# A change to a kernel

A Trainium2 kernel in raw Bass for eight cores. Each change is traced through the code before it is run; then its result is given, and at the end why.

## The inputs

From the reference program:

~~~python
D_MODEL = 1024
BATCH = 8
SEQ = 2048
DEPTH = 4
DEC_BATCH = 32
DEC_SEQ = 64
PAST_LEN = 1024
CHUNK = 64
HEAD_DIM = 64
N_HEADS = 8
KV_HEADS = 2
GROUP = N_HEADS // KV_HEADS
WINDOW = 128
WIN_CHUNKS = WINDOW // CHUNK
ATTN_WIDTH = N_HEADS * HEAD_DIM
KV_WIDTH = KV_HEADS * HEAD_DIM
CONV_DIM = 256
CONV_W = 3
MEM_HEADS = 4
MEM_WIDTH = MEM_HEADS * HEAD_DIM
N_MEM = 256
MIX_WIDTH = ATTN_WIDTH + CONV_DIM + MEM_WIDTH
SPLIT_IDX = [ATTN_WIDTH, ATTN_WIDTH + KV_WIDTH, ATTN_WIDTH + 2 * KV_WIDTH,
             ATTN_WIDTH + 2 * KV_WIDTH + CONV_DIM, ATTN_WIDTH + 2 * KV_WIDTH + 2 * CONV_DIM,
             ATTN_WIDTH + 2 * KV_WIDTH + 3 * CONV_DIM]
IN_WIDTH = ATTN_WIDTH + 2 * KV_WIDTH + 3 * CONV_DIM + MEM_WIDTH
D_FF = ((8 * D_MODEL // 3 + 255) // 256) * 256
EPS = 1e-6
ATTN_SCALE = HEAD_DIM ** -0.5
NEG = -1e30
kernel_name = "hymba_swa_sink_shortconv_memxattn_stream"
def setup_inputs(seed: int = 0) -> dict:
    key = jax.random.key(seed)
    ks = jax.random.split(key, 24)
    f32 = jnp.float32
    nrm = lambda k, shape, scale: jax.random.normal(k, shape, f32) * scale
    gain = lambda k, shape: 1.0 + 0.05 * jax.random.normal(k, shape, f32)
    win_rows = min(WINDOW, PAST_LEN)
    return {
        "x_prompt": nrm(ks[0], (BATCH, SEQ, D_MODEL), 1.0),
        "x_sample": nrm(ks[1], (DEC_BATCH, DEC_SEQ, D_MODEL), 1.0),
        "mem_prompt": nrm(ks[2], (BATCH, N_MEM, D_MODEL), 1.0),
        "cache_win_k": nrm(ks[3], (DEPTH, DEC_BATCH, win_rows, KV_HEADS, HEAD_DIM), 1.0),
        "cache_win_v": nrm(ks[4], (DEPTH, DEC_BATCH, win_rows, KV_HEADS, HEAD_DIM), 1.0),
        "cache_conv": nrm(ks[5], (DEPTH, DEC_BATCH, CONV_W - 1, CONV_DIM), 1.0),
        "cache_mem_k": nrm(ks[6], (DEPTH, DEC_BATCH, N_MEM, MEM_HEADS, HEAD_DIM), 1.0),
        "cache_mem_v": nrm(ks[7], (DEPTH, DEC_BATCH, N_MEM, MEM_HEADS, HEAD_DIM), 1.0),
        "attn_norm_g": gain(ks[8], (DEPTH, D_MODEL)),
        "w_in": nrm(ks[9], (DEPTH, D_MODEL, IN_WIDTH), D_MODEL ** -0.5),
        "q_norm_g": gain(ks[10], (DEPTH, HEAD_DIM)),
        "k_norm_g": gain(ks[11], (DEPTH, HEAD_DIM)),
        "sinks": nrm(ks[12], (DEPTH, N_HEADS), 0.5),
        "conv_w": nrm(ks[13], (DEPTH, CONV_W, CONV_DIM), CONV_W ** -0.5),
        "mem_norm_g": gain(ks[14], (DEPTH, D_MODEL)),
        "w_mem_kv": nrm(ks[15], (DEPTH, D_MODEL, 2 * MEM_WIDTH), D_MODEL ** -0.5),
        "mq_norm_g": gain(ks[16], (DEPTH, HEAD_DIM)),
        "mk_norm_g": gain(ks[17], (DEPTH, HEAD_DIM)),
        "out_norm_g": gain(ks[18], (DEPTH, MIX_WIDTH)),
        "w_out": nrm(ks[19], (DEPTH, MIX_WIDTH, D_MODEL), MIX_WIDTH ** -0.5),
        "ffn_norm_g": gain(ks[20], (DEPTH, D_MODEL)),
        "w_gate_up": nrm(ks[21], (DEPTH, D_MODEL, 2 * D_FF), D_MODEL ** -0.5),
        "w_down": nrm(ks[22], (DEPTH, D_FF, D_MODEL), D_FF ** -0.5),
    }
~~~

## The kernel

This version passes the check below. Parts that the changes do not touch are left out, as marked.

~~~python
import numpy as np
from contextlib import ExitStack
import concourse.bass as bass
import concourse.mybir as mybir
from concourse.bass_utils import run_bass_kernel_spmd
F32 = mybir.dt.float32
BF16 = mybir.dt.bfloat16
AF = mybir.ActivationFunctionType
ALU = mybir.AluOpType
DEPTH = 4
D = 1024
NCORES = 8
NG = 4
T = 576
TP = 512
# ... lines 16 to 21 left out
ORDER = [(2 * h + i, l) for h in range(2) for l in range(DEPTH) for i in range(2)]
NS = len(ORDER)
LAST = NS - 1
XBUF = [[0, 1, 2, 3], [4, 5, 6, 7], [8, 9, 0, 1], [2, 3, 4, 5]]
ITEMS = ["w0", "m0", "w1", "w2", "w3", "ws", "m1", "ms"]
NI = len(ITEMS)
# ... lines 28 to 43 left out
    def mark(self, *key):
        self.n += self.by
        self.value[key] = self.n
        return self.sem, self.by
    def at(self, *key):
        return self.sem, self.value.get(key, 0)
# ... lines 50 to 52 left out
    def wait_ge(self, sem, value):
        if self.e is not None and self.seen.get(sem.name, 0) < value:
            self.seen[sem.name] = value
            self.e.wait_ge(sem, value)
class Nothing:
    def then_inc(self, sem, by):
        return self
    def wait_ge(self, sem, value):
        return self
    def matmul(self, *a, **k):
        return self
    def activation(self, **k):
        return self
    def tensor_tensor(self, **k):
        return self
# ... lines 68 to 73 left out
    def memset(self, *a):
        return self
# ... lines 76 to 79 left out
def build_program():
    nc = bass.Bass("TRN2", target_bir_lowering=False)
    L = DEPTH
# ... lines 83 to 86 left out
    xT_in = din("xT", [NG, 4, 128, 2 * T])
# ... lines 88 to 96 left out
    yT = dout("yT", [NG, 4, 128, 2 * T])
# ... lines 98 to 105 left out
    tiles = [("in", 0, t) for t in (0, 4, 5, 1, 2, 6)] + [("mem", 0, 7), ("mem", 0, 8), ("in", 0, 3)]
# ... lines 107 to 118 left out
    with ExitStack() as es:
        def sb(name, shape, dt):
            return es.enter_context(nc.sbuf_tensor(name, shape, dt))
        def signal(name, by=1):
            return Signal(es.enter_context(nc.semaphore(name)), by)
        xp = [sb("x%d" % i, [128, 2, T], F32) for i in range(10)]
        xa = sb("xa", [128, 8, T], BF16)
        mx = sb("mx", [128, 8, T], BF16)
        uq = sb("uq", [128, 8, T], BF16)
        kf = sb("kf", [128, T], F32)
        kh = sb("kh", [128, T], BF16)
# ... lines 130 to 133 left out
        a_f = sb("a_f", [128, 4, T], F32)
        pb = sb("pb", [128, 2, T + 2], F32)
        yb = sb("yb", [128, 2, T], F32)
        psm = sb("psm", [128, 2, 4], F32)
        sq = [sb("sq%d" % i, [128, 2, T], F32) for i in range(2)]
        sqs = [sb("sqs%d" % i, [128, T], BF16) for i in range(2)]
        sqh = sb("sqh0", [128, T], BF16)
        rs = [sb("rs%d" % i, [128, T], F32) for i in range(4)]
        pT = [sb("pT%d" % i, [128, 2, 512], BF16) for i in range(4)]
        pTs = [sb("pTs%d" % i, [128, 512], BF16) for i in range(2)]
        den = [sb("den%d" % i, [128, 512], F32) for i in range(2)]
# ... lines 145 to 152 left out
        esink = sb("esink", [128, L * 4], F32)
# ... lines 154 to 158 left out
        wb = [sb("w%d" % i, [128, 2048], BF16) for i in range(NW)]
        mrstd = sb("mrstd", [128, 256], F32)
        act = sb("act", [128, NJ, T], BF16)
        xs = [xa[:].rearrange("p a t -> p (a t)").bitcast(F32)[:, 2 * T * i:2 * T * i + 2 * T].rearrange("p (a t) -> p a t", a=2)
              for i in range(2)]
        ps = [es.enter_context(nc.psum_tensor("ps%d" % i, [128, 1024], F32)) for i in range(4)]
        mm_in, mm_hn, mm_sc, mm_pv = signal("mm_in"), signal("mm_hn"), signal("mm_sc"), signal("mm_pv")
        mm_ns, mm_out, mm_up, mm_dn, mm_mem = signal("mm_ns"), signal("mm_out"), signal("mm_up"), signal("mm_dn"), signal("mm_mem")
        a_uq, a_sqh, a_ln, a_rs, a_v = signal("a_uq"), signal("a_sqh"), signal("a_ln"), signal("a_rs"), signal("a_v")
        a_sq, a_exp, a_dln, a_den, a_silu = signal("a_sq"), signal("a_exp"), signal("a_dln"), signal("a_den"), signal("a_silu")
        a_mem, a_sink, a_cb, a_lift = signal("a_mem"), signal("a_sink"), signal("a_cb"), signal("a_lift")
# ... lines 170 to 176 stand in the diff
        ld_mvc = [signal("ld_mvc%d" % i, 16) for i in range(4)]
        ld_m = [signal("ld_m%d" % i, 16) for i in range(4)]
        st_g, st_p = [signal("st_g%d" % i, 16) for i in range(4)], [signal("st_p%d" % i, 16) for i in range(2)]
        st_y, st_m, st_d = [signal("st_y%d" % i, 16) for i in range(4)], [signal("st_m%d" % i, 16) for i in range(4)], signal("st_d", 16)
# ... lines 181 to 187 stand in the diff
        def gcol(l, j, n=1):
            return gtab[:, l * GL + j: l * GL + j + n]
        def xc(g, c):
            return xp[XBUF[g][c // 2]][:, c % 2, :]
        def xpair(g, i):
            return xp[XBUF[g][i]]
        def mc(c):
            return xp[8 + c // 4][:, c // 2 % 2, 256 * (c % 2):256 * (c % 2) + 256]
        def mpair(i):
            return xp[8 + i // 2][:, i % 2, 0:512]
        def u2(u, n=H):
            return halves(ps[u][:], n)
        def vones(i, h):
            return vall[:, i, h:h + 2, :].rearrange("p b n -> p (b n)")
        def memn(l):
            if l == 0:
                return [act[:, c, 0:256] for c in range(8)]
            w = wb[place["memn", l] % NW]
            return [w[:, 256 * c:256 * c + 256] for c in range(8)]
        mst = [den[i // 2][:, 256 * (i % 2):256 * (i % 2) + 256] for i in range(4)]
        mrs = [pT[i][:].rearrange("p a b -> p (a b)").bitcast(F32)[:, 0:256] for i in range(2)]
        def x_ready(s, i):
            g, l = ORDER[s]
            return ld_x[XBUF[g][i]].at(g) if l == 0 else v_x.at("dn", s - 2, 2 * i + 1, 1)
        def place_of(k, h=None):
            item, lo = ITEMS[k], slice(0, 128) if h is None else slice(64 * h, 64 * h + 64)
            if item == "ms":
                return pb[lo, :, TP:T]
            if item[0] == "m":
                return pb[lo, int(item[1]), 0:TP]
            return a_f[lo, :, TP:T] if item == "ws" else a_f[lo, :, 128 * int(item[1]):128 * int(item[1]) + 128]
        def raw_values(k, h):
            item = ITEMS[k]
            n = {"ms": 128, "ws": 256}.get(item, 512)
            v = ps[3][64 * h:64 * h + 64, 512 * h:512 * h + n]
            if item == "ms":
                return v.rearrange("p (c t) -> p c t", c=2)
            return v if item[0] == "m" else v.rearrange("p (a t) -> p a t", a=4)
        def emptied(n):
            kind, a, *b = tiles[n]
            if kind == "in":
                return mm_in.at(a, {0: "q1", 1: "q3", 2: "v", 6: "m1", 4: "cc1", 5: "cx1", 3: "cb1"}[b[0]])
            if kind == "out":
                return mm_out.at(a, 2 * b[0] + 1, 1) if a == LAST else mm_out.at(a, 2 * b[0] + 1)
            if kind == "up":
                return mm_up.at(a, b[0], 1)
# ... lines 234 to 236 left out
        def tensor_program(e):
            w = Waits(e)
            free = {}
            def tile(*key, k=8):
                n = place[key]
                width = WD.shape[-1] if key[0] == "dn" else 2048
                w.wait_ge(*ld_w[n % NW].at(n))
                return wb[n % NW][:, 0:width].rearrange("p (k n) -> p k n", k=k)
            def bank(u):
                for b in (u, (u, 0), (u, 1)):
                    if b in free:
                        for sem, value in free[b] if isinstance(free[b], list) else [free[b]]:
                            w.wait_ge(sem, value)
            def half_product(u, b, wv, co, src, si, chunk=None):
                for kc in range(8):
                    if chunk is not None:
                        w.wait_ge(*chunk(kc))
                    m = e.matmul(ps[u][:, 512 * b:512 * b + H], wv[:, kc, co:co + 128], src[:, kc, H * si:H * si + H], start=kc == 0,
# ... lines 255 to 259 left out
            def sums(u, ones, src, sem, by, first=True, last=True):
                for si in range(2):
                    m = e.matmul(ps[u][:, 512 * si:512 * si + H], ones[:], src[:, H * si:H * si + H], start=first, stop=last)
                m.then_inc(sem, by)
            def inputs(s):
                g, l = ORDER[s]
                cols = {"q0": (0, 0), "q1": (0, 128), "q2": (1, 0), "q3": (1, 128), "k": (2, 0), "v": (2, 128), "m0": (6, 0),
                        "m1": (6, 128), "cc0": (4, 0), "cc1": (4, 128), "cx0": (5, 0), "cx1": (5, 128), "cb0": (3, 0), "cb1": (3, 128)}
                for name in INPUTS:
# ... lines 269 to 285 left out
                    if name == "v":
                        for tt in range(5):
                            t0 = 128 * tt if tt < 4 else 448
                            o = ps[u][:, 128 * tt:128 * tt + 128]
# ... lines 290 to 298 left out
            def memory(l, ua, ub):
# ... lines 300 to 302 left out
                for c in range(2):
                    for kc in range(8):
                        w.wait_ge(*v_mem.at(l, "n", kc))
                        m = e.matmul(ps[ua][:, 512 * c:512 * c + 256], wv[:, kc, 128 * c:128 * c + 128], mn[kc], start=kc == 0, stop=kc == 7)
# ... lines 307 to 310 left out
                for kt in range(2):
                    for kc in range(8):
                        m = e.matmul(ps[ub][:, 512 * kt:512 * kt + 256], mn[kc][:, 128 * kt:128 * kt + 128], wv[:, kc, :], start=kc == 0,
# ... lines 314 to 317 left out
                for c in range(2):
                    w.wait_ge(*a_mem.at(l, "q%d" % c))
                    e.matmul(ps[ua][:, 512 * c:512 * c + 256], bd64[:], sqs[c][:, 0:256], start=True, stop=True).then_inc(
                        *mm_mem.mark(l, "s%d" % c))
                free[ua] = a_mem.at(l, "l1")
            def scores(s, k):
                g, l = ORDER[s]
                item = ITEMS[k]
# ... lines 326 to 331 left out
                w.wait_ge(*v_car.at(BEFORE[s]))
                if item[0] == "w" and item != "ws":
                    p = int(item[1])
                    qc = 128 * p
                    for kd in range(0 if 4 * g + p > 0 else 1, 2):
                        for h in range(2):
                            lo = slice(64 * h, 64 * h + 64)
                            if kd:
                                keys = kh[lo, qc:qc + 128]
                            elif p:
                                keys = kh[lo, qc - 128:qc]
                            else:
                                keys = kcar[l][lo, :]
                            m = e.matmul(ps[us[h]][:, 512 * kd:512 * kd + 512], keys, uq[lo, 0:4, qc:qc + 128], start=True, stop=True,
                                         tile_position=(64 * h, 0))
                elif item == "ws":
                    w.wait_ge(*ld_c["kcT"].at(s))
                    for kd in range(2):
                        for h in range(2):
                            lo = slice(64 * h, 64 * h + 64)
                            keys = kh[lo, 448:576] if kd else kcT[lo, :]
                            m = e.matmul(ps[us[h]][:, 256 * kd:256 * kd + 256], keys, uq[lo, 0:4, TP:T], start=True, stop=True,
                                         tile_position=(64 * h, 0))
                elif item == "ms":
                    w.wait_ge(*v_uq.at(s, "m1"))
                    w.wait_ge(*ld_c["mkcT"].at(s))
                    for c in range(2):
                        for kt in range(2):
                            for h in range(2):
                                lo = slice(64 * h, 64 * h + 64)
                                m = e.matmul(ps[us[h]][:, 128 * c + 64 * kt:128 * c + 64 * kt + 64], mkcT[lo, c, 128 * kt:128 * kt + 128],
                                             uq[lo, 4 + c, TP:T], start=True, stop=True, tile_position=(64 * h, 0))
                else:
                    c = int(item[1])
                    w.wait_ge(*v_uq.at(s, "m%d" % c))
                    w.wait_ge(*v_mem.at(l, "k%d" % c))
                    for kt in range(2):
                        for h in range(2):
                            lo = slice(64 * h, 64 * h + 64)
                            m = e.matmul(ps[us[h]][:, 512 * kt:512 * kt + 512], mkh[l][lo, c, 128 * kt:128 * kt + 128], uq[lo, 4 + c, 0:TP],
                                         start=True, stop=True, tile_position=(64 * h, 0))
                m.then_inc(*mm_sc.mark(s, k))
                free[us[0]] = a_exp.at(s, k, 0)
                free[us[1]] = a_exp.at(s, k, 1)
            def values(s, k):
                g, l = ORDER[s]
                item = ITEMS[k]
                u = 3
# ... lines 380 to 386 stand in the diff
                        for kd in range(2):
                            m = e.matmul(ps[u][:, 512 * h:512 * h + 256], vones(4 if kd else 9, h), pTs[h][:, 256 * kd:256 * kd + 256],
                                         start=kd == 0, stop=kd == 1)
                        m.then_inc(*mm_pv.mark(s, k, h))
                elif item == "ms":
                    for i in range(4):
                        w.wait_ge(*ld_mvc[i].at(s))
                    for h in range(2):
                        for c in range(2):
                            for kt in range(2):
                                m = e.matmul(ps[u][:, 512 * h + 64 * c:512 * h + 64 * c + 64], vones(26 + 2 * kt + c, h),
                                             pp[h][:, 0, 128 * c + 64 * kt:128 * c + 64 * kt + 64], start=kt == 0, stop=kt == 1)
                        m.then_inc(*mm_pv.mark(s, k, h))
                elif item[0] == "m":
                    c = int(item[1])
                    w.wait_ge(*v_mem.at(l, "v1"))
                    for h in range(2):
                        for kt in range(2):
                            m = e.matmul(ps[u][:, 512 * h:512 * h + 512], vones(10 + 4 * l + 2 * kt + c, h), pp[h][:, kt, :], start=kt == 0,
                                         stop=kt == 1)
                        m.then_inc(*mm_pv.mark(s, k, h))
# ... lines 408 to 419 stand in the diff
                for c in range(8):
                    for si in range(2):
                        for k in range(NJ):
                            if k % 11 == 0:
                                wv = tile("dn", s, c, k // 11, k=11)
                            if k == 0:
                                bank((0, si))
                            if c == 0 and si == 0:
                                w.wait_ge(*v_act.at(s, k))
                            m = e.matmul(ps[0][:, 512 * si:512 * si + H], wv[:, k % 11, :], act[:, k, H * si:H * si + H], start=k == 0,
                                         stop=k == NJ - 1)
# ... lines 431 to 435 left out
            def attention(s):
# ... lines 437 to 447 left out
                for k in range(NI):
                    if k + 1 < NI:
                        scores(s, k + 1)
                    values(s, k)
                    fill(FILL[2 + k])
                    if k == NI - 2:
# ... lines 454 to 457 left out
                        sums(1, ones512, sqs[0], *mm_ns.mark(s, "a1"), first=False)
# ... lines 459 to 488 left out
            def last_sums(si):
                w.wait_ge(*v_sqs.at(LAST, "h", si))
                bank((3, 1))
                e.matmul(ps[3][:, 512:512 + H], ones1024[:], sqs[0][:, H * si:H * si + H], start=True, stop=True).then_inc(
# ... lines 493 to 508 left out
            def xsums(s):
# ... lines 510 to 513 left out
                sums(1, ones1024, sqs[1], *mm_ns.mark(s, "x1"), first=False)
# ... lines 515 to 523 left out
            def tokens():
                for i in range(4):
                    w.wait_ge(*a_mem.at("t", i))
                    for j in range(2):
                        m = e.matmul(ps[1][:, 0:256], ones1024[:], sqs[i % 2][:, 256 * j:256 * j + 256], start=i + j == 0, stop=i + j == 4)
# ... lines 529 to 545 left out
        def scalar_program(e):
# ... lines 547 to 564 left out
            def head(s, name, before=None):
# ... lines 566 to 568 left out
                if name[0] != "c":
                    if before is not None:
                        w.wait_ge(*mm_hn.at(s, before))
# ... lines 572 to 576 left out
            def inputs(s):
                sums = [name[1:] for name in INPUTS if name[0] == "."]
                for n, name in enumerate(INPUTS):
# ... lines 580 to 583 left out
                    elif name[0] == ".":
                        head_norm(s, name[1:])
                    elif name == "k":
# ... lines 587 to 589 left out
                    elif name == "v":
                        u = bank_of["v"]
                        w.wait_ge(*mm_in.at(s, "v"))
                        if s:
                            w.wait_ge(*v_car.at(s - 1))
                        e.activation(out=vtok[:, 0:4], in_=ps[u][:, 0:512].rearrange("p (t h n) -> p t h n", t=4, h=2), func=AF.Copy)
                        e.activation(out=vtok[64:128, 4], in_=ps[u][64:128, 512:640].rearrange("p (t n) -> p t n", t=2),
                                     func=AF.Copy).then_inc(*a_v.mark(s))
                    elif name in ("cb0", "cb1"):
                        w.wait_ge(*mm_in.at(s, name))
                        e.activation(out=halves(a_f[:, int(name[2]), :]), in_=u2(bank_of[name]), func=AF.Copy).then_inc(*a_cb.mark(s, name))
                    elif name not in ("cx0", "cx1"):
# ... lines 602 to 604 left out
                    if n == H3 and s:
                        w.wait_ge(*v_add.at(s - 1, "h2"))
                        square(sq[0][:], xpair(ORDER[s - 1][0], 3)[:], s - 1, "h3")
                    if name == "cx1" and s == 0:
                        memory(0, 1, 2)
            def memory(l, ua, ub):
                for c in range(2):
                    w.wait_ge(*mm_mem.at(l, "k%d" % c))
                    if l:
                        w.wait_ge(*v_at.at(2 * l - 1, NI - 1))
                    e.activation(out=mst[c], in_=ps[ua][:, 512 * c:512 * c + 256], func=AF.Copy).then_inc(*a_mem.mark(l, "k%d" % c))
# ... lines 616 to 619 left out
                for kt in range(2):
                    w.wait_ge(*mm_mem.at(l, "v%d" % kt))
                    e.activation(out=mst[2 + kt], in_=ps[ub][:, 512 * kt:512 * kt + 256], func=AF.Copy).then_inc(*a_mem.mark(l, "v%d" % kt))
                for c in range(2):
                    w.wait_ge(*mm_mem.at(l, "s%d" % c))
                    e.activation(out=mrs[c], in_=ps[ua][:, 512 * c:512 * c + 256], func=AF.Ln, bias=EPS).then_inc(*a_mem.mark(l, "l%d" % c))
# ... lines 626 to 628 left out
            def exps(s, k):
                g, l = ORDER[s]
                item = ITEMS[k]
                w.wait_ge(*mm_sc.at(s, k))
                for h in range(2):
                    u, p = 1 + h, pT[2 * (k % 2) + h]
                    if item == "ws":
                        e.activation(out=pTs[h][:, 0:256], in_=ps[u][:, 0:256], func=AF.Exp, scale=0.125)
                        m = e.activation(out=pTs[h][64:128, 256:512], in_=ps[u][64:128, 256:512], func=AF.Exp, scale=0.125)
                    else:
                        if k > 1:
                            w.wait_ge(*mm_pv.at(s, k - 2, h))
                        if item == "ms":
                            m = e.activation(out=p[:, 0, 0:256], in_=ps[u][:, 0:256], func=AF.Exp, scale=0.125)
                        else:
                            k0 = 1 if k == 0 and g == 0 else 0
                            m = e.activation(out=p[:, k0:2, :], in_=u2(u, 512)[:, k0:2, :], func=AF.Exp, scale=0.125)
                    m.then_inc(*a_exp.mark(s, k, h))
            def weigh(s, k):
                item = ITEMS[k]
                n = {"ms": 128, "ws": 256}.get(item, 512)
                d = den[k % 2]
                if item[0] == "m":
                    if k > 1:
                        w.wait_ge(*v_at.at(s, k - 2))
                    for h in range(2):
                        w.wait_ge(*mm_pv.at(s, k, h))
                        m = e.activation(out=d[64 * h:64 * h + 64, 0:n], in_=ps[3][64 - 64 * h:128 - 64 * h, 512 * h:512 * h + n],
                                         func=AF.Ln)
                else:
                    for h in range(2):
                        w.wait_ge(*mm_pv.at(s, k, h))
                        m = e.activation(out=place_of(k, h), in_=raw_values(k, h), func=AF.Copy)
                    m.then_inc(*a_lift.mark(s, k))
                    w.wait_ge(*v_den.at(s, k))
                    m = e.activation(out=d[:, 0:n], in_=d[:, 0:n], func=AF.Ln)
                m.then_inc(*a_dln.mark(s, k))
                w.wait_ge(*a_dln.at(s, k))
                e.activation(out=d[:, 0:n], in_=d[:, 0:n], func=AF.Exp, scale=-1.0).then_inc(*a_den.mark(s, k))
            def xsquare(s, i):
                w.wait_ge(*x_ready(s, i))
                w.wait_ge(*mm_in.at(s - 1, "cb1"))
                if i > 1:
                    w.wait_ge(*v_add.at(s, "x%d" % (i - 1)))
                square(xs[1 if i == 0 else 0], xpair(ORDER[s][0], i)[:], s, "x%d" % i)
            def hsquare(s, i):
# ... lines 675 to 677 left out
                elif i == 1:
# ... lines 679 to 681 left out
                square(sq[1 if i == 0 else 0][:], xpair(ORDER[s][0], i)[:], s, "h%d" % i)
            def attention(s):
                more = s < LAST
# ... lines 685 to 690 left out
                for k in range(NI):
                    if k + 1 < NI:
                        exps(s, k + 1)
                    if k == NI - 1:
# ... lines 695 to 698 left out
                    if k == NI - 2:
                        w.wait_ge(*v_at.at(s, ITEMS.index("ws")))
                        w.wait_ge(*v_sqs.at(s, "conv"))
                        square(sq[1][:], a_f[:, 0:2, :], s, "a0")
                        w.wait_ge(*v_add.at(s - 1, "h3"))
                        square(sq[0][:], a_f[:, 2:4, :], s, "a1")
                    if SQ_FIRST:
                        weigh(s, k)
                    if k in XSQUARE and more:
                        xsquare(s + 1, XSQUARE.index(k))
                w.wait_ge(*v_at.at(s, NI - 1))
                w.wait_ge(*v_sqs.at(s, "a0"))
                square(sq[1][:], pb[:, :, 0:T], s, "mem")
                if more:
# ... lines 713 to 729 left out
            def last_norm():
# ... lines 731 to 735 left out
                for si in range(2):
                    t = slice(H * si, H * si + H)
                    for i in range(4):
                        w.wait_ge(*v_x.at("out", s, 2 * i + 1, si))
                        e.activation(out=squares4[i][:, :, t], in_=xpair(ORDER[s][0], i)[:, :, t], func=AF.Square).then_inc(
                            *a_sq.mark(s, "h%d" % i, si))
                    w.wait_ge(*mm_ns.at(s, "h", si))
                    e.activation(out=r[:, t], in_=ps[3][:, 512:512 + H], func=AF.Ln, bias=EPS).then_inc(*a_ln.mark(s, "h", si))
                    w.wait_ge(*a_ln.at(s, "h", si))
                    e.activation(out=r[:, t], in_=r[:, t], func=AF.Exp, scale=-0.5).then_inc(*a_rs.mark(s, "h", si))
            w.wait_ge(*ld_g.at())
            for l in range(L):
                m = e.activation(out=esink[:, 4 * l:4 * l + 4], in_=gcol(l, 42, 4), func=AF.Exp)
# ... lines 749 to 753 left out
            for i in range(4):
                w.wait_ge(*ld_m[i].at())
# ... lines 756 to 759 left out
            e.activation(out=mrstd[:], in_=ps[1][:, 0:256], func=AF.Ln, bias=EPS).then_inc(*a_mem.mark("tl"))
# ... lines 761 to 771 left out
        def vector_program(e):
# ... lines 773 to 778 left out
            def fold(src, o, *key):
                e.tensor_tensor(out=sqs[o][:], in0=src[:, 0, :], in1=src[:, 1, :], op=ALU.add).then_inc(*v_sqs.mark(*key))
            def gather(two, *key):
                e.tensor_tensor(out=two[1][:], in0=two[1][:], in1=two[0][:], op=ALU.add).then_inc(*v_add.mark(*key))
            def head_scale(s, name):
                l = ORDER[s][1]
# ... lines 785 to 787 left out
            def inputs(s):
                g, l = ORDER[s]
                for n, name in enumerate(INPUTS):
# ... lines 791 to 798 left out
                    elif name == "k":
# ... lines 800 to 804 left out
                    elif name == ".k":
                        keys(s)
                        hscale(s - 1, 6, 7)
                    elif name == "v":
                        u = bank_of["v"]
                        w.wait_ge(*a_v.at(s))
                        if g == NG - 1:
                            w.wait_ge(*st_g[3].at(s - 2))
                            e.tensor_copy(out=stg[0][:], in_=ps[u][:, 384:512]).then_inc(*v_stg.mark(s, "vp"))
                        w.wait_ge(*st_g[1].at(s - 1))
                        e.tensor_copy(out=stg[1][64:128, :], in_=ps[u][64:128, 512:640]).then_inc(*v_stg.mark(s, "v"))
                        hscale(s - 1, 2, 6)
                    elif name == "cb0":
# ... lines 818 to 828 left out
            def convolution(s, part):
                if part == 0:
                    borders(s)
                elif part < 3:
                    taps(s, part - 1)
                elif part == 3:
                    tails(s)
                else:
                    c = part - 4
                    w.wait_ge(*a_cb.at(s, "cb%d" % c))
                    w.wait_ge(*v_cnv.at(s, c, 5))
                    e.tensor_tensor(out=yb[:, c, :], in0=a_f[:, c, :], in1=yb[:, c, :], op=ALU.mult).then_inc(*v_cb.mark(s, "cb%d" % c))
            def hscale(s, c0, c1):
                if s < 0:
                    return
                g, l = ORDER[s]
# ... lines 845 to 848 left out
            def products(s, c):
                w.wait_ge(*mm_in.at(s, "cx%d" % c))
                w.wait_ge(*a_uq.at(s, "cc%d" % c))
                e.tensor_tensor(out=halves(pb[:, c, 2:2 + T]), in0=u2(bank_of["cx%d" % c]), in1=halves(uq[:, 6 + c, :]),
                                op=ALU.mult).then_inc(*v_pb.mark(s, "cx%d" % c))
            def borders(s):
                g, l = ORDER[s]
                if g == 0:
                    e.memset(pb[:, :, 0:2], 0.0)
                else:
                    w.wait_ge(*v_ptl.at(BEFORE[s], "car"))
                    e.tensor_copy(out=pb[:, :, 0:2], in_=pcar[l][:])
                w.wait_ge(*ld_cv.at())
                e.tensor_copy(out=psm[:, :, 0:2], in_=cv[:, 16 * l:16 * l + 16].rearrange("p (c s r) -> p c s r", c=2, s=4)[:, :, g, :])
                w.wait_ge(*v_pb.at(s, "cx1"))
                e.tensor_copy(out=psm[:, :, 2:4], in_=pb[:, :, 2 + TP:4 + TP]).then_inc(*v_cnv.mark(s, "psm"))
            def taps(s, c):
                l = ORDER[s][1]
                col = [gcol(l, 36 + 2 * r + c) for r in range(3)]
                w.wait_ge(*v_cnv.at(s, "psm"))
                e.tensor_scalar(out=yb[:, c, :], in0=pb[:, c, 0:T], scalar1=col[0], scalar2=None, op0=ALU.mult).then_inc(*v_cnv.mark(s, c, 0))
                for r in (1, 2):
                    w.wait_ge(*v_cnv.at(s, c, r - 1))
                    e.scalar_tensor_tensor(out=yb[:, c, :], in0=pb[:, c, r:r + T], scalar=col[r], in1=yb[:, c, :], op0=ALU.mult,
                                           op1=ALU.add).then_inc(*v_cnv.mark(s, c, r))
            def tails(s):
                g, l = ORDER[s]
                for r in range(3):
                    for c in range(2):
                        col = gcol(l, 36 + 2 * r + c)
                        w.wait_ge(*v_cnv.at(s, c, 2 + r))
                        y = yb[:, c, TP:TP + 2]
                        if r == 0:
                            m = e.tensor_scalar(out=y, in0=psm[:, c, 0:2], scalar1=col, scalar2=None, op0=ALU.mult)
                        else:
                            m = e.scalar_tensor_tensor(out=y, in0=psm[:, c, r:r + 2], scalar=col, in1=y, op0=ALU.mult, op1=ALU.add)
                        m.then_inc(*v_cnv.mark(s, c, 3 + r))
                w.wait_ge(*st_p[0].at(s - 1))
                e.tensor_copy(out=ptl[0][:], in_=pb[:, :, T:T + 2]).then_inc(*v_ptl.mark(s, 0))
                if g == NG - 1:
                    w.wait_ge(*st_p[1].at(s - 2))
                    e.tensor_copy(out=ptl[1][:], in_=pb[:, :, TP:TP + 2]).then_inc(*v_ptl.mark(s, 1))
                else:
                    e.tensor_copy(out=pcar[l][:], in_=pb[:, :, TP:TP + 2]).then_inc(*v_ptl.mark(s, "car"))
            def keys(s):
                g, l = ORDER[s]
# ... lines 895 to 897 left out
                if g == NG - 1:
                    scale(kf[:, 384:TP], kf[:, 384:TP], gcol(l, 33), r[:, 384:TP], *v_stg.mark(s, "kp"))
                scale(kf[:, TP:T], kf[:, TP:T], gcol(l, 33), r[:, TP:T], *v_stg.mark(s, "k"))
            def memory_tokens(l):
# ... lines 902 to 904 left out
                    w.wait_ge(*a_mem.at("tr"))
                for c, mn in enumerate(memn(l)):
                    scale(mn, mc(c), gcol(l, 16 + c), mrstd[:], *v_mem.mark(l, "n", c))
            def memory(l):
                for c in range(2):
                    w.wait_ge(*a_mem.at(l, "r%d" % c))
                    scale(mst[c], mst[c], gcol(l, 35), mrs[c], *v_mem.mark(l, "f%d" % c))
                for c in range(2):
                    w.wait_ge(*v_mem.at(l, "f%d" % c))
                    e.tensor_copy(out=mkh[l][:, c, :], in_=mst[c]).then_inc(*v_mem.mark(l, "k%d" % c))
                for kt in range(2):
# ... lines 916 to 929 stand in the diff
                if k < 2 and s in (0, *(t + 1 for t in MEMSTEP)):
                    for i in range(4):
                        w.wait_ge(*st_m[i].at(MEMSTEP[s - 1] if s else 0))
                w.wait_ge(*a_sink.at())
                for h in range(2):
                    w.wait_ge(*mm_pv.at(s, k, h))
                    m = e.tensor_tensor(out=den[k % 2][64 * h:64 * h + 64, 0:n].rearrange("p (a q) -> p a q", a=4),
                                        in0=ps[3][64 - 64 * h:128 - 64 * h, 512 * h:512 * h + n].rearrange("p (a q) -> p a q", a=4),
                                        in1=esink[64 * h:64 * h + 64, 4 * l:4 * l + 4].unsqueeze(2).to_broadcast([64, 4, n // 4]), op=ALU.add)
                m.then_inc(*v_den.mark(s, k))
            def lift(s, k):
                for h in range(2):
                    w.wait_ge(*mm_pv.at(s, k, h))
                    m = e.tensor_copy(out=place_of(k, h), in_=raw_values(k, h))
                m.then_inc(*v_lift.mark(s, k))
            def divide(s, k):
                item = ITEMS[k]
                n = {"ms": 128, "ws": 256}.get(item, 512)
                o, d = place_of(k), den[k % 2][:, 0:n]
                if item == "ms":
                    d = d.rearrange("p (c t) -> p c t", c=2)
                elif item[0] == "w":
                    d = d.rearrange("p (a t) -> p a t", a=4)
                if item[0] == "m":
                    w.wait_ge(*v_lift.at(s, k))
                w.wait_ge(*a_den.at(s, k))
                e.tensor_tensor(out=o, in0=o, in1=d, op=ALU.mult).then_inc(*v_at.mark(s, k))
            def out_scale(s, name, c0, c1):
                l = ORDER[s][1]
                r = rsb(s, name)
                src, m0 = {"a": (a_f, 0), "conv": (yb, 4), "mem": (pb, 6)}[name]
                for c in range(c0, c1):
                    scale(mx[:, m0 + c, :], src[:, c, 0:T], gcol(l, 24 + m0 + c), r[:], *v_mx.mark(s, name, c))
            def xadd(s, i):
                c, si = i // 2, i % 2
                o = xc(ORDER[s][0], c)[:, H * si:H * si + H]
                w.wait_ge(*mm_dn.at(s, c, si, 1))
                w.wait_ge(*(v_x.at("out", s, c, 1) if s == LAST else v_x.at("out", s, c)))
                e.tensor_tensor(out=o, in0=ps[0][:, 512 * si:512 * si + H], in1=o, op=ALU.add).then_inc(*v_x.mark("dn", s, c, si))
            def attention(s):
                g, l = ORDER[s]
                due = [0]
                def xadds(upto):
                    while s and due[0] < min(upto, 16):
                        xadd(s - 1, due[0])
                        due[0] += 1
                more = s < LAST
# ... lines 977 to 983 stand in the diff
                        denominators(s, k)
# ... lines 985 to 992 stand in the diff
                    if k == CONV:
                        w.wait_ge(*mm_up.at(s - 1, NJ - 1, 1))
                        out_scale(s, "conv", 0, 2)
                    if k == NI - 2:
                        w.wait_ge(*a_sq.at(s, "a0"))
                        w.wait_ge(*mm_ns.at(s, "x1"))
                        fold(sq[1], 1, s, "a0")
                        w.wait_ge(*a_sq.at(s, "a1"))
                        w.wait_ge(*mm_ns.at(s, "conv"))
                        fold(sq[0], 0, s, "a1")
                    if k == NI - 2 and more:
# ... lines 1004 to 1011 left out
                if g < NG - 1:
                    e.tensor_copy(out=kcar[l][:], in_=kh[:, 384:512])
                    e.tensor_copy(out=vcar[l], in_=vtok[:, 3]).then_inc(*v_car.mark(s))
                if more:
# ... lines 1016 to 1020 left out
                if more:
# ... lines 1022 to 1036 left out
            def xscale(s, c0, c1):
                g, l = ORDER[s]
# ... lines 1039 to 1043 left out
            def hadd(s, c):
                g, l = ORDER[s]
# ... lines 1046 to 1048 left out
                e.tensor_tensor(out=o, in0=u2(TURN[c % 4]), in1=o, op=ALU.add).then_inc(*v_x.mark("out", s, c))
            def outputs(s):
                more = s < LAST
                if more:
# ... lines 1053 to 1056 left out
                for c in range(3, 7):
                    if more:
# ... lines 1059 to 1066 left out
            def last_outputs():
                s = LAST
                g, l = ORDER[s]
                for si in range(2):
# ... lines 1071 to 1079 left out
                    t = slice(H * si, H * si + H)
                    e.tensor_tensor(out=sqs[0][:, t], in0=sq[1][:, 0, t], in1=sq[1][:, 1, t], op=ALU.add).then_inc(*v_sqs.mark(s, "h", si))
                last_scale(1, 0, 8)
            def last_hadd(c, si):
                b = (8 * si + c) % 7
                o = xc(ORDER[LAST][0], c)[:, H * si:H * si + H]
                w.wait_ge(*mm_out.at(LAST, c, si))
                w.wait_ge(*x_ready(LAST, c // 2))
                e.tensor_tensor(out=o, in0=ps[b // 2][:, 512 * (b % 2):512 * (b % 2) + H], in1=o, op=ALU.add).then_inc(
                    *v_x.mark("out", LAST, c, si))
            def last_gather(i, si):
                t = slice(H * si, H * si + H)
# ... lines 1092 to 1095 left out
                e.tensor_tensor(out=sq[1][:, :, t], in0=sq[1][:, :, t], in1=squares4[i][:, :, t], op=ALU.add).then_inc(
                    *v_add.mark(LAST, "h%d" % i, si))
            def last_scale(si, c0, c1):
                g, l = ORDER[LAST]
                t = slice(H * si, H * si + H)
# ... lines 1101 to 1125 left out
            w.wait_ge(*ld_g.at())
# ... lines 1127 to 1146 left out
        def gpsimd_program(e):
            w = Waits(e)
            for n, key in enumerate(tiles):
# ... lines 1150 to 1157 left out
                if n == 0:
                    w.wait_ge(*ld_x[XBUF[0][2]].at(0))
                e.dma_start(out=wb[n % NW][:, 0:src.shape[-1]], in_=src).then_inc(*ld_w[n % NW].mark(n))
        def caches(e, w, s):
            g, l = ORDER[s]
            w.wait_ge(*mm_pv.at(s - 1, NI - 1, 1))
            e.dma_start(out=kcT[:], in_=kcT_in[l, g]).then_inc(*ld_c["kcT"].mark(s))
            e.dma_start(out=vc, in_=vc_in[l, g].rearrange("p (h n) -> p h n", h=2)).then_inc(*ld_c["vc"].mark(s))
            e.dma_start(out=mkcT[:], in_=mkcT_in[l, g].rearrange("(c p) k -> p c k", p=128)).then_inc(*ld_c["mkcT"].mark(s))
            for i in range(4):
                kt, c = i // 2, i % 2
                e.dma_start(out=mvc[:, i], in_=mvc_in[l, g, 128 * kt:128 * kt + 128, 128 * c:128 * c + 128].rearrange(
                    "p (h n) -> p h n", h=2)).then_inc(*ld_mvc[i].mark(s))
        def sync_program(e):
            w = Waits(e)
            def load_x(g, i):
                b = XBUF[g][i]
                e.dma_start(out=xp[b][:], in_=xT_in[g, i]).then_inc(*ld_x[b].mark(g))
            def heads_out(s):
                g, l = ORDER[s]
                w.wait_ge(*v_stg.at(s, "k"))
                e.dma_start(out=o_ks[l, g, :, 64:128], in_=kf[:, TP:T]).then_inc(*st_g[0].mark(s))
                if g == NG - 1:
                    w.wait_ge(*v_stg.at(s, "kp"))
                    e.dma_start(out=o_kp[l], in_=kf[:, 384:TP]).then_inc(*st_g[2].mark(s))
                w.wait_ge(*v_ptl.at(s, 0))
                e.dma_start(out=o_cs[l, :, :, g, :], in_=ptl[0][:]).then_inc(*st_p[0].mark(s))
                if g == NG - 1:
                    w.wait_ge(*v_ptl.at(s, 1))
# ... lines 1187 to 1191 left out
            def memory_out(l):
                for c in range(2):
                    w.wait_ge(*v_mem.at(l, "f%d" % c))
# ... lines 1195 to 1198 left out
            def store_y(s):
                g = ORDER[s][0]
                if g == 0:
                    w.wait_ge(*v_mem.at(DEPTH - 1, "n", 7))
# ... lines 1203 to 1208 left out
                for i in range(4):
                    if s == LAST and i == 3:
                        for c, t0, t1, si in ((0, 0, T, 1), (1, 0, H, 0), (1, H, T, 1)):
                            w.wait_ge(*v_x.at("dn", s, 6 + c, si))
                            e.dma_start(out=yT[g, 3, :, T * c + t0:T * c + t1], in_=xpair(g, 3)[:, c, t0:t1]).then_inc(*st_y[3].mark(g, c, si))
# ... lines 1214 to 1220 left out
            e.dma_start(out=gtab[:], in_=gtab_in).then_inc(*ld_g.mark())
            for i in range(4):
                load_x(0, i)
            for i in range(4):
                e.dma_start(out=mpair(i), in_=memT_in[i]).then_inc(*ld_m[i].mark())
            e.dma_start(out=cv[:], in_=cv_in).then_inc(*ld_cv.mark())
            w.wait_ge(*ld_w[8 % NW].at(8))
# ... lines 1228 to 1270 left out
def _prep_shared(inp):
    L = DEPTH
# ... lines 1273 to 1318 left out
def _prep_core(inp, core):
    L = DEPTH
# ... lines 1321 to 1343 left out
def kernel(**inputs):
    L = DEPTH
# ... lines 1346 to 1351 left out
    for core in range(NCORES):
# ... lines 1353 to 1367 left out
    for core in range(NCORES):
# ... lines 1369 to 1383 left out
~~~

## The check

Each version is built for the chip and then run in the instruction-level simulator with its race detector on. The run must end, and the outputs must be finite and agree with the reference within bounds. A version can fail by a data race, a semaphore race, a deadlock, NaN or inf, wrong values, a read of memory that it has not written, or a refusal by the build. The simulator fills memory that was never written with NaN and refuses most reads of bytes that still belong to an earlier tile.

## Change 1, to the kernel above

~~~diff
--- before.py
+++ after.py
@@ -170,7 +170,7 @@
         v_set, v_uq, v_kf, v_kh, v_stg = signal("v_set"), signal("v_uq"), signal("v_kf"), signal("v_kh"), signal("v_stg")
         v_add, v_sqs, v_xa, v_mx, v_x = signal("v_add"), signal("v_sqs"), signal("v_xa"), signal("v_mx"), signal("v_x")
         v_act, v_pb, v_cb, v_den, v_at = signal("v_act"), signal("v_pb"), signal("v_cb"), signal("v_den"), signal("v_at")
-        v_msk, v_car, v_ptl, v_cnv, v_mem, v_lift = [signal(n) for n in ("v_msk", "v_car", "v_ptl", "v_cnv", "v_mem", "v_lift")]
+        v_car, v_ptl, v_cnv, v_mem, v_lift = [signal(n) for n in ("v_car", "v_ptl", "v_cnv", "v_mem", "v_lift")]
         ld_w = [signal("ld_w%d" % i, 16) for i in range(NW)]
         ld_x = [signal("ld_x%d" % i, 16) for i in range(10)]
         ld_g, ld_cv, ld_c = signal("ld_g", 16), signal("ld_cv", 16), {k: signal("ld_" + k, 16) for k in ("kcT", "vc", "mkcT")}
@@ -181,7 +181,7 @@
         stores = st_g + st_p + st_y + st_m + [st_d]
         signals = [mm_in, mm_hn, mm_sc, mm_pv, mm_ns, mm_out, mm_up, mm_dn, mm_mem, a_uq, a_sqh, a_ln, a_rs, a_v, a_sq, a_exp, a_dln,
                    a_den, a_silu, a_mem, a_sink, a_cb, a_lift, v_lift, v_set, v_uq, v_kf, v_kh, v_stg, v_add, v_sqs, v_xa, v_mx, v_x, v_act, v_pb, v_cb,
-                   v_den, v_at, v_msk, v_car, v_ptl, v_cnv, v_mem, ld_g, ld_cv] + ld_w + ld_x + list(ld_c.values()) + ld_mvc + ld_m + stores
+                   v_den, v_at, v_car, v_ptl, v_cnv, v_mem, ld_g, ld_cv] + ld_w + ld_x + list(ld_c.values()) + ld_mvc + ld_m + stores
         squares4 = [sq[1], sq[0], xs[0], xs[1]]
         rs_slot = {}
         bank_of = {name: TURN[i % 4] for i, name in enumerate(INPUTS)}
@@ -380,7 +380,7 @@
                 bank(u)
                 pp = pT[2 * (k % 2):2 * (k % 2) + 2]
                 for h in range(2):
-                    w.wait_ge(*(v_msk.at(s, k, h) if item in ("w0", "w1", "w2", "w3") else a_exp.at(s, k, h)))
+                    w.wait_ge(*a_exp.at(s, k, h))
                 if item == "ws":
                     w.wait_ge(*ld_c["vc"].at(s))
                     for h in range(2):
@@ -408,12 +408,22 @@
                 else:
                     p = int(item[1])
                     w.wait_ge(*a_v.at(s))
-                    k0 = 0 if 4 * g + p > 0 else 1
+                    before = p - 1 if p else 5 + l
+                    first = 4 * g + p == 0
+                    def block(kd, c, h, lo=slice(0, 128), **more):
+                        return e.matmul(ps[u][:, 512 * h:512 * h + 512].rearrange("p (a t) -> p a t", a=4)[:, :, 64 * c:64 * c + 64],
+                                        vones(p if kd else before, h)[lo], pp[h][lo, kd, :].rearrange(
+                                            "p (a t) -> p a t", a=4)[:, :, 64 * c:64 * c + 64], **more)
+                    low, high = slice(0, 64), slice(64, 128)
+                    block(1, 0, 0, low, start=True, stop=first, tile_position=(0, 0))
+                    if not first:
+                        block(0, 1, 1, high, start=True, stop=False, tile_position=(64, 0))
+                        block(0, 1, 0, high, start=True, stop=False, tile_position=(64, 0))
+                    block(1, 0, 1, low, start=True, stop=first, tile_position=(0, 0))
                     for h in range(2):
-                        for kd in range(k0, 2):
-                            vi = p if kd else p - 1 if p else 5 + l
-                            m = e.matmul(ps[u][:, 512 * h:512 * h + 512], vones(vi, h), pp[h][:, kd, :], start=kd == k0, stop=kd == 1)
-                        m.then_inc(*mm_pv.mark(s, k, h))
+                        if not first:
+                            block(0, 0, h, start=False, stop=True)
+                        block(1, 1, h, start=first, stop=True).then_inc(*mm_pv.mark(s, k, h))
                 free[u] = [a_dln.at(s, k), v_lift.at(s, k)] if item[0] == "m" else [v_den.at(s, k), a_lift.at(s, k)]
             def down(s):
                 free[0, 0] = free[0, 1] = free[0]
@@ -916,14 +926,6 @@
                     w.wait_ge(*a_mem.at(l, "v%d" % kt))
                     e.tensor_copy(out=mvb[l][:, 2 * kt:2 * kt + 2], in_=mst[2 + kt].rearrange("p (c h n) -> p c h n", c=2, h=2)).then_inc(
                         *v_mem.mark(l, "v%d" % kt))
-            def masks(s, k):
-                g, l = ORDER[s]
-                for h in range(2):
-                    p = pT[2 * (k % 2) + h]
-                    w.wait_ge(*a_exp.at(s, k, h))
-                    if k or g:
-                        e.memset(p[0:64, 0, :].rearrange("p (a t) -> p a t", a=4)[:, :, 64:128].bitcast(F32), 0.0)
-                    e.memset(p[64:128, 1, :].rearrange("p (a t) -> p a t", a=4)[:, :, 0:64].bitcast(F32), 0.0).then_inc(*v_msk.mark(s, k, h))
             def denominators(s, k):
                 l = ORDER[s][1]
                 n = 256 if ITEMS[k] == "ws" else 512
@@ -977,7 +979,6 @@
                 w.wait_ge(*a_sq.at(s, "conv"))
                 w.wait_ge(*mm_ns.at(s - 1, "h"))
                 fold(sq[1], 0, s, "conv")
-                masks(s, 0)
                 for k in range(NI):
                     done = sum(FILL[:2 + k])
                     if ITEMS[k][0] == "w":
@@ -985,8 +986,6 @@
                     else:
                         lift(s, k)
                     xadds((done + 14) // 22)
-                    if k + 1 < NI and ITEMS[k + 1] in ("w1", "w2", "w3"):
-                        masks(s, k + 1)
                     xadds((done + 20) // 22)
                     divide(s, k)
                     xadds((done + 28) // 22)
~~~

### Trace

1. Hunks in order. (a) The `v_msk` semaphore is dropped from creation. (b) `v_msk` leaves the `signals` list. (c) In `values`, every item now waits on `a_exp.at(s, k, h)`. (d) The w0..w3 branch replaces full 128-key products over `pT` by `block` products on 64-query chunks, some of them on 64-key halves, into `ps[3]` banks h=0 (columns 0:512) and h=1 (512:1024). (e) `masks`, the memsets on `pT`, is deleted. (f) Its call before the item loop goes. (g) Its call inside the loop goes.

2. Hunks a, b. Printed uses of `v_msk` are its creation, the list, `masks`, and the wait in `values`; all four go. Some lines are left out, and none printed still names it. One semaphore fewer, with nothing in the printed code counting the list.

3. Hunk c. Who writes `pT` before TensorE reads it? `exps` marks `a_exp` per (s, k, h) on the activation, and `values` waits for both h. Item w0 at g=0 writes only `p[:, 1:2, :]` (`k0 = 1`); the new branch reads kd=0 only under `if not first`, with `first = 4 * g + p == 0`, the same condition because ITEMS[0] is w0. At g=0, p=1, `k0` is 0 and both halves are written. No unwritten bytes are read.

4. Reuse of `pT`: does the next exponential overwrite data still being read? `exps` at k>1 waits `mm_pv.at(s, k - 2, h)`. For h=0 that mark now rides on `block(1, 1, 0)`, which comes after all three other products reading `pp[0]`. For h=1 it rides on the last product. TensorE matmuls complete in program order, so the wait covers every read.

5. Waits removed with `masks`: VectorE no longer waits `a_exp(s,k,h)`. Do later VectorE operations lean on it? `denominators` waits `mm_pv.at(s, k, h)`, which follows TensorE's `a_exp` wait; `divide` waits `a_den`. The items they read are therefore still ordered after the exponentials, by the `mm_pv` wait.

6. Operand legality. `vones(...)` is [128, 128] and `[lo]` takes partitions 0:64 or 64:128; the moving slice takes the same `lo`. `tile_position` (0,0) and (64,0) match those starts, as in `scores`. The output is [128, 4, 64] with step 128 in the middle, inside one 2 KiB bank; the moving operand is [K, 4, 64]. Both have 256 columns. The partition stays in dim 0. The shapes agree.

7. Arithmetic wanted. The old masks zeroed kd=0, keys 0:64, queries 64:128, and kd=1, keys 64:128, queries 0:64. So chunk 0 needs kd=0 full plus kd=1 low; chunk 1 needs kd=0 high plus kd=1 full. The new set is (1,0,low), (0,0,full), (0,1,high), (1,1,full). As a list of products it is right, and `before` repeats the old `vi`.

8. Row tiles. Could two TensorE writes from rows 0:64 and 64:128 hit one bank together? The order is low to bank 0, high to bank 1, high to bank 0, low to bank 1. Adjacent pairs in different row tiles use different banks, except none: position 2 and 3 share a row tile, and 1 and 3 share bank 0 with a product between them. Product 3 needs row tile 64, which product 2 is using with 256 columns; product 1 was issued before product 2 and completes first. No conflict is shown by these lines; the order looks chosen for this.

9. Written bits, first trip (s=0, g=0, p=0, `first` true). h=0: (1,0,low) start, stop; h=1 likewise, in the other bank. Then `block(1, 1, h, start=True)` clears the bank's bits but not data. Chunk 0 is already complete and is not added to again. This trip is correct.

10. Middle trip, g=0, p=1, `first` false. The Trainium skill's page on PSUM states that a matmul with `first_mm` clears the bits, not the data, over the whole 2 KiB bank on the quadrants written; M is 128 here, so all four quadrants. Taking `start=True` as that flag, bank 0: (1,0,0,low) clears the bank, writes chunk 0 columns, sets their bits. Then `block(0, 1, 0, high, start=True, ...)` clears the whole bank again, chunk 0 included, and sets only chunk 1 columns.

11. Then `block(0, 0, 0, start=False)` goes to chunk 0, whose bits are clear: it overwrites rather than adds. The low-half current keys are lost from chunk 0 in head half 0. `block(1, 1, 0, start=False)` finds chunk 1 set and adds correctly.

12. Bank 1 has the mirror order: (0,1,1,high) start, then `block(1, 0, 1, low, start=True, ...)` clears chunk 1's bits. `block(0, 0, 1)` adds to chunk 0 correctly. `block(1, 1, 1)` overwrites chunk 1 and loses the previous block's high keys.

13. Can anything between set the bits back? Only TensorE writes change them, and the four products are consecutive on the bank in this branch. Strided outputs set only the columns addressed, so chunk 1's write does not restore chunk 0. The suspicion follows through to a failure.

14. Last trips: g=3, p=3, `first` false, the same loss. Every item of w0..w3 except p=0 of g=0 is hit, at every layer. Each affected query loses 64 of its 192 keys; the ones columns lose the same terms, so numerator and denominator stay consistent and finite, plus the sink. The attention averages are over the wrong key set: finite but clearly different.

15. Does anything fail earlier? `bank(u)` still waits for `free[3]`, and `free[u]` is unchanged. VectorE reading bank 0 after `mm_pv` h=0 while TensorE writes bank 1 is a different bank. `mm_pv` still gets two increments per item, so the counts match their waits. No deadlock or semaphore race appears.

16. Weighing: the second `start=True` per bank erases an open group's bits on every item of w0..w3 with `first` false, certain on every schedule. The row-tile adjacency is only a weak alternative. The forecast is finite outputs that miss the reference.

Verdict before the run: it gives wrong values (chance of passing: 10 in 100).

### Result

The version failed with a data race.

~~~text
PsumBankConflict: PSUM bank conflict (core 0): PE WRITE(ps3) and the earlier PE WRITE(ps3) both use PSUM bank 6, partitions 0-31, and nothing orders them: the earlier instruction is PE instruction #333 and engine PE is only synchronized with PE instructions through #328. PSUM collision: two Tensor Engine matmuls from different row tiles (stationary operands at SBUF partitions 0 and 64, tiling mode 64x128) write the same PSUM bank quadrant (partitions 0-127 and 0-127) without ordering. The PE array runs different row tiles of one tiling mode concurrently; on trn2 this is NRT error 1004 (PSUM_COLLISION) at 4 or more fp32 columns per matmul and silently wrong sums at 1-2 columns.
Prior Instruction I-462 :  PE Matmult out=[dt.float32@ps3_set:[[1024, 128], [128, 4], [1, 64]]] in=[dt.bfloat16@pT0_set+512:[[1024, 64], [128, 4], [1, 64]], dt.bfloat16@vall_set+192:[[5760, 64], [1, 128]]] start_tensor_calc=True stop_tensor_calc=False tile_size=(64, 128) tile_position=(0, 0) 
Current Instruction I-464 :  PE Matmult out=[dt.float32@ps3_set+64:[[1024, 128], [128, 4], [1, 64]]] in=[dt.bfloat16@pT0_set+65600:[[1024, 64], [128, 4], [1, 64]], dt.bfloat16@vall_set+368640:[[5760, 64], [1, 128]]] start_tensor_calc=True stop_tensor_calc=False tile_size=(64, 128) tile_position=(64, 0) 
~~~

## Trying a fix

The message names two matmuls of one item, `w1` at g=0. I-462 is `block(1, 0, 0, low, ...)`, stationary operand at partition 0 and output `ps3`; I-464 is `block(0, 1, 0, high, ...)`, partition 64, output `ps3+64`. Both write bank 6, and #333 is ordered only through #328. Step 8 saw the pair but took program order as completion. The matmul between them uses the other bank and signals nothing. The high products set it off, and bank 7 has the mirror pair. A repair must make TensorE wait for the low products before any high one; a count on `mm_pv` serves both banks. Steps 10 to 12 hold too: the second `start=True` in each bank clears the bits of the chunk already written. The high products must therefore use `start=False`; their columns' bits are clear, so they overwrite.

~~~diff
--- before.py
+++ after.py
@@ -417,8 +417,10 @@
                     low, high = slice(0, 64), slice(64, 128)
                     block(1, 0, 0, low, start=True, stop=first, tile_position=(0, 0))
+                    m = block(1, 0, 1, low, start=True, stop=first, tile_position=(0, 0))
                     if not first:
-                        block(0, 1, 1, high, start=True, stop=False, tile_position=(64, 0))
-                        block(0, 1, 0, high, start=True, stop=False, tile_position=(64, 0))
-                    block(1, 0, 1, low, start=True, stop=first, tile_position=(0, 0))
+                        m.then_inc(*mm_pv.mark(s, k, "low"))
+                        w.wait_ge(*mm_pv.at(s, k, "low"))
+                        block(0, 1, 1, high, start=False, stop=False, tile_position=(64, 0))
+                        block(0, 1, 0, high, start=False, stop=False, tile_position=(64, 0))
                     for h in range(2):
                         if not first:
~~~

The wait covers both low products, so neither high product can share a bank with one in flight. One `start=True` remains per bank, and each chunk then gets its two products. The added count moves every later `mm_pv` value, but waits look values up by key. `w0` at g=0 already ran a full product after a low one in one bank. The remaining risks are a full product after a high one, and how left-out lines or the simulator treat the flags. Chance of passing: 82 in 100.

The patched version stopped with an error in the simulator.

~~~text
RuntimeError: I-468: start=False matmul into ps3 outside an open accumulation group in that PSUM bank (none started, already stopped, or the data belongs to another group): missing start=True?
~~~

### A second try, on top of the first

The run shows the first fault gone: the message names no bank conflict, and the first patch's wait stands between the low and high products. Another fault, which the conflict hid, now shows. The message says that I-468 uses `start=False` on `ps3` outside an open group of its bank. I-462 was the first product of the item. If the numbering is unchanged and the wait takes one number, I-463 is the second low product, I-465 and I-466 the high ones, I-467 `block(0, 0, 0)` and I-468 `block(1, 1, 0)`. That fits: `block(0, 0, h, start=False, stop=True)` closes the bank's group while chunk 1 still lacks its last product. The bank now has one start, so it needs one stop, on `block(1, 1, h)`, which carries `mm_pv`. A second start would clear written bits.

~~~diff
--- before.py
+++ after.py
@@ -425,5 +425,5 @@
                     for h in range(2):
                         if not first:
-                            block(0, 0, h, start=False, stop=True)
+                            block(0, 0, h, start=False, stop=False)
                         block(1, 1, h, start=first, stop=True).then_inc(*mm_pv.mark(s, k, h))
                 free[u] = [a_dln.at(s, k), v_lift.at(s, k)] if item[0] == "m" else [v_den.at(s, k), a_lift.at(s, k)]
~~~

Each bank now has one group: low opens it, high and the full previous-block product keep it open, and `block(1, 1, h)` closes it before VectorE or ScalarE reads. The high products appear to have been accepted with `start=False`, so an open group may reach fresh columns. On the chip the stop flag changes nothing in the written bits. The risk is that the simulator tracks stops by column, leaving chunk 0 unclosed, or a later fault. Chance of passing: 85 in 100.

The patched version passed the check.

The run confirms that the wait after the low products and the later stop satisfy the check. Only the stop of `block(0, 0, h)` changed in the second try, so the refused product was a `block(1, 1, h)`; the count that makes it I-468 stays inferred. Nothing was run on a chip. The later stop meets only the simulator's rule, since the PSUM page measured no effect of the stop flag; the first patch had already removed both faults that a chip would meet. The patches together cure the bank conflict and the repeated start, and give up the overlap of low with high products. Try 1's "must" is too strict: any real ordering between the two row tiles of each bank would do. In try 1, #333 is not "ordered only through #328": it is the earlier write, outside the synchronised range. "One `start=True` remains per bank" fails for `first`, which has two (`start=first`); so does "one group".

## Why change 1 failed

The rule is on the Trainium skill's PSUM page: different row tiles may not access one bank at the same time, and software must synchronise them. Disjoint columns do not help.

The w0..w3 branch of the kernel before change 1 used full 128-partition products, so it had no row tiles. It also gave each head half its own bank, with one start and one stop.

The runs add the simulator's rule for groups: a stop closes the bank's group, and a later `start=False` product there is refused even at columns that the stopping product did not write. A bank with one start takes its stop on its last product.

On a chip, the page measured error 1004 for such pairs. The TensorE page's in-order start and completion do not keep row tiles apart, since they run concurrently. This interleaved order is not run.

The trace in hindsight. Step 8 closed the pair with "product 1 was issued before product 2 and completes first". That treated completion before product 2 as completion before product 3 starts writing. Product 2 has another row tile, so it may run beside product 1, and its place in the queue orders nothing between 1 and 3. Step 8 also left out products 2 and 4, which pair in bank 1 in the same way, and step 16 called this "a weak alternative".

Steps 10 to 13 name a second fault, the repeated `start=True` in one bank. By the PSUM page it holds, but its wrong values were never run, since the check stopped first. The patched version lacks it: outside `first`, only the low product of each bank starts a group. In `first`, the second start does no harm, as step 9 found.

To carry over. When a product is split into row tiles, list every bank and quadrant each `tile_position` writes: two row tiles of one tiling mode sharing a bank and quadrant need real ordering, and a product of another bank between them is not one. Check also that no second `start=True` reaches a bank and quadrant while a group there still lacks a product, and, for the simulator, that the stop comes on the last product.
